# A change to a kernel

A Trainium2 kernel in Tile for eight cores. Each change is traced through the code before it is run; then its result is given, and at the end why.

## The inputs

From the reference program:

~~~python
D_MODEL = 1024
BATCH = 1
SEQ = 128
DEPTH = 2
DEC_BATCH = 1
DEC_SEQ = 1024
PAST_LEN = 128
GRID_W = 64
N_EVEN = (DEPTH + 1) // 2
N_ODD = DEPTH // 2
MIX_W = D_MODEL
N_MOD = 6
EPS = 1e-6
MLA_HEADS = D_MODEL // 128
QK_NOPE = 64
QK_ROPE = 32
V_DIM = 64
QK_DIM = QK_NOPE + QK_ROPE
Q_RANK = 3 * D_MODEL // 8
KV_RANK = D_MODEL // 4
ROPE_THETA = 10000.0
Q_BLOCK = 128
GM_GROUPS = 4
GM_CH = D_MODEL // 8
GM_W = GM_GROUPS * GM_CH
CHUNK = 128
CONV_W = D_MODEL // 2
CONV_K = 31
POOL_GROUPS = 4
POOL_CH = D_MODEL // 8
POOL_W = POOL_GROUPS * POOL_CH
POOL_WINDOWS = (2, 4, 8, 16)
D_FF = 11 * D_MODEL // 4
FFN_K = 3
EV_IN = Q_RANK + KV_RANK + QK_ROPE + 2 * GM_W
OD_IN = 2 * CONV_W + POOL_W
kernel_name = "hybrid_diffusion_mla_gmlp_conv_pool_step"
~~~

The reference program's inputs, by name, type and shape, before any split over the cores:

~~~text
x_prompt: bfloat16 [1, 128, 1024]
x_sample: bfloat16 [1, 1024, 1024]
c: bfloat16 [1, 1024]
cache_ckv: bfloat16 [1, 1, 128, 256]
cache_kpe: bfloat16 [1, 1, 128, 32]
c_ctx: bfloat16 [1024]
w_mod: bfloat16 [2, 1024, 6144]
b_mod: bfloat16 [2, 6144]
g_norm_mix: bfloat16 [2, 1024]
g_norm_ffn: bfloat16 [2, 1024]
ev_w_in: bfloat16 [1, 1024, 1696]
ev_g_q: bfloat16 [1, 384]
ev_w_q_up: bfloat16 [1, 384, 768]
ev_g_kv: bfloat16 [1, 256]
ev_w_kv_up: bfloat16 [1, 256, 1024]
ev_g_qn: bfloat16 [1, 96]
ev_g_kn: bfloat16 [1, 96]
ev_g_gv: bfloat16 [1, 4, 128]
ev_w_spatial: bfloat16 [1, 4, 128, 128]
ev_b_spatial: bfloat16 [1, 4, 128]
ev_w_out: bfloat16 [1, 1024, 1024]
od_w_in: bfloat16 [1, 1024, 1536]
od_w_dw: bfloat16 [1, 31, 512]
od_b_dw: bfloat16 [1, 512]
od_g_cn: bfloat16 [1, 512]
od_w_pool: bfloat16 [1, 4, 128, 128]
od_s_pool: bfloat16 [1, 512]
od_w_out: bfloat16 [1, 1024, 1024]
ffn_w_in: bfloat16 [2, 1024, 5632]
ffn_w_dw: bfloat16 [2, 3, 5632]
ffn_b_dw: bfloat16 [2, 5632]
ffn_w_out: bfloat16 [2, 2816, 1024]
~~~

## The kernel

This version passes the check below. Parts that the changes do not touch are left out, as marked.

~~~python
import numpy as np
import ml_dtypes
import concourse.bass as bass
import concourse.tile as tile
from concourse import mybir
BF = mybir.dt.bfloat16
F32 = mybir.dt.float32
F32R = mybir.dt.float32r
ALU = mybir.AluOpType
ACTF = mybir.ActivationFunctionType
AX = mybir.AxisListType
GROUPS = [list(range(8))]
EPS = 1e-6
NL, NX, NT = 128, 16, 144
NK = 160
# ... lines 16 to 46 left out
def kernel(tc, ins, outs, dbg=None):
    nc = tc.nc
    V, S, P, T, SY = nc.vector, nc.scalar, nc.gpsimd, nc.tensor, nc.sync
# ... lines 50 to 65 left out
    def act_set(i):
        S.add_instruction(mybir.InstLoadActFuncSet(name=nc.get_next_instruction_name(), act_func_set_id=i,
                                                   engine=mybir.EngineType.Activation, ins=[], outs=[]))
    cp = es.enter_context(tc.sbuf_pool(name="const", bufs=1))
    PS = {"n": 0}
    def psum_layout(na, nb):
        if "stack" in PS:
            PS["stack"].close()
        PS["stack"] = ExitStack()
# ... lines 75 to 81 stand in the diff
        return PS["pool"].tile([128, w], dt, name=f"pa{cnt[0]}", tag="pa", bufs=PS["na"])
    def p2(dt=F32, w=1024):
        cnt[0] += 1
        return PS["pool"].tile([128, w], dt, name=f"pb{cnt[0]}", tag="pb", bufs=PS["nb"])
    def warm(rhs, n):
        ps = p1()
        for i in range(n):
            T.matmul(ps[:, 0:512], ident[:], rhs, start=True, stop=True)
    def t_(pool, shape, dt, name):
        return pool.tile(shape, dt, name=name)
# ... lines 92 to 96 left out
    def ag(dst, src, out_t, pat="R p f -> S p R f"):
        with tc.collective(replica_groups=GROUPS, shared_outs=[out_t], sems=1) as cc:
            (r,) = cc.sems
            inc = cc.remote_dma_broadcast_einops(dst, src, remote_sem=r, repeat=pat)
            cc.wait_inc(r, inc, acquire=[out_t])
    def rs(dst, src):
        with tc.collective(replica_groups=GROUPS, shared_outs=[dst], shared_ins=[src], sems=1) as cc:
            (r,) = cc.sems
            inc = cc.remote_dma_broadcast_einops(dst, src, remote_sem=r, reduce="R p S f -> S p f", op=ALU.add)
            cc.wait_inc(r, inc, acquire=[dst], acquire_for_writing=[src])
    AC = nc.scalar
    fl = lambda k: ins[k][tuple(slice(None) for _ in ins[k].shape)].flatten().rearrange("(r f) -> r f", f=128)
    ev = ExitStack()
    ep = ev.enter_context(tc.sbuf_pool(name="ev", bufs=1))
    def cpt(shape, dt, name, tag):
        return cp.tile(shape, dt, name=name, tag=tag, bufs=1)
    crow = t_(cp, [16, 128], BF, "crow")
    AC.dma_start(out=crow[0:8, :], in_=ins["c"][:, :].flatten().rearrange("(r f) -> r f", f=128))
    AC.dma_start(out=crow[8:16, :], in_=ins["c_ctx"][:].rearrange("(r f) -> r f", f=128))
    ident = t_(cp, [128, 128], BF, "ident")
    AC.dma_start(out=ident[:], in_=id_d[:, :])
    xlat = t_(ep, [128, 1024], BF, "xlat")
    AC.dma_start(out=xlat[:], in_=ins["x_sample"][0])
    xctx = t_(ep, [16, 1024], BF, "xctx")
    AC.dma_start(out=xctx[:], in_=ins["x_prompt"][0])
    act_set(LNEXP)
    wmA = t_(ep, [128, 8, 256], BF, "wmA")
    SY.dma_start(out=wmA[:], in_=ins["w_mod"][0, :, bass.ds(pid * 256, 256)].rearrange("(k p) c -> p k c", p=128))
    vrow = t_(ep, [128, 128], BF, "vrow")
    P.memset(vrow[:], 0.0)
    w_in = cpt([128, 8, 1696], BF, "ev_w_in_s", "big0")
    wi_src = ins["ev_w_in"][0].rearrange("(k p) c -> p k c", p=128)
    SY.dma_start(out=w_in[:, :, 384:672], in_=wi_src[:, :, 384:672])
    brow = t_(ep, [96, 128], BF, "brow")
    SY.dma_start(out=brow[:], in_=fl("b_mod"))
    for k, a, b in (("g_norm_mix", 0, 16), ("ev_g_q", 44, 47), ("ev_g_kv", 47, 49), ("ev_g_gv", 63, 67)):
        SY.dma_start(out=vrow[a:b, :], in_=fl(k))
    SY.dma_start(out=vrow[61:62, 0:96], in_=ins["ev_g_qn"][:, :])
    SY.dma_start(out=vrow[62:63, 0:96], in_=ins["ev_g_kn"][:, :])
    SY.dma_start(out=w_in[:, :, 0:384], in_=wi_src[:, :, 0:384])
    ckrow = t_(ep, [16, 288], BF, "ckrow")
    SY.dma_start(out=ckrow[:, 0:256], in_=ins["cache_ckv"][0, 0])
    SY.dma_start(out=ckrow[:, 256:288], in_=ins["cache_kpe"][0, 0])
    w_kvu = t_(ep, [128, 2, 1024], BF, "w_kvu")
    SY.dma_start(out=w_kvu[:], in_=ins["ev_w_kv_up"][0].rearrange("(k p) c -> p k c", p=128))
    permf = t_(ep, [96, 96], F32, "permf")
    SY.dma_start(out=permf[:], in_=pm_d[:, :])
# ... lines 144 to 146 left out
    SY.dma_start(out=ropec[64:96, :], in_=cs_d[0:32, bass.ds(pid * 128, 128)])
    SY.dma_start(out=ropes[64:96, :], in_=cs_d[32:64, bass.ds(pid * 128, 128)])
    w_qu = ep.tile([128, 3, 768], BF, name="w_qu", tag="w_qu", bufs=1)
    SY.dma_start(out=w_qu[:], in_=ins["ev_w_q_up"][0].rearrange("(k p) c -> p k c", p=128))
    SY.dma_start(out=w_in[:, :, 1184:1696], in_=wi_src[:, :, 1184:1696])
    SY.dma_start(out=w_in[:, :, 672:1184], in_=wi_src[:, :, 672:1184])
    wmB = cpt([128, 8, 512], BF, "wmB", "big1")
    SY.dma_start(out=wmB[:], in_=ins["w_mod"][0, :, bass.ds(pid * 512 + 2048, 512)].rearrange("(k p) c -> p k c", p=128))
    wsrow = t_(ep, [128, 4, 128], BF, "wsrow")
    SY.dma_start(out=wsrow[:], in_=ins["ev_w_spatial"][0].rearrange("g p q -> p g q"))
    wsrx = t_(ep, [16, 4, 128], BF, "wsrx")
    SY.dma_start(out=wsrx[:], in_=ins["ev_w_spatial"][0, :, bass.ds(pid * 16, 16), :].rearrange("g p q -> p g q"))
    bsrow = t_(ep, [1, 4, NT], BF, "bsrow")
    SY.dma_start(out=bsrow[:, :, 0:128], in_=ins["ev_b_spatial"][0:1])
    SY.dma_start(out=bsrow[:, :, 128:NT], in_=ins["ev_b_spatial"][0:1, :, bass.ds(pid * 16, 16)])
    gvb = t_(ep, [128, 512], BF, "gvb")
    SY.dma_start(out=gvb[:], in_=ins["ev_g_gv"][:, :, :].flatten().partition_broadcast(128))
    vrow2 = t_(ep, [32, 128], BF, "vrow2")
    P.memset(vrow2[:], 0.0)
    for k, a, b in (("g_norm_ffn", 0, 16), ("od_b_dw", 16, 20), ("od_g_cn", 20, 24), ("od_s_pool", 24, 28)):
        SY.dma_start(out=vrow2[a:b, :], in_=fl(k))
    fw = {}
    frow = t_(ep, [8, 2, 384], BF, "frow")
    P.memset(frow[:], 0.0)
    def load_ffn_in(l):
        fw[l] = [cpt([128, 8, 704], BF, f"fw_in{l}", "fw_in"), None]
        for s in range(2):
            SY.dma_start(out=fw[l][0][:, :, s * 352:(s + 1) * 352],
                         in_=ins["ffn_w_in"][l, :, bass.ds(pid * 352 + s * 2816, 352)].rearrange("(k p) c -> p k c", p=128))
    def load_ffn_out(l):
        fw_out = cpt([128, 3, 1024], BF, f"fw_out{l}", "fw_out")
        fw[l][1] = fw_out
        SY.dma_start(out=fw_out[:, 0:2, :], in_=ins["ffn_w_out"][l, bass.ds(pid * 352, 256), :].rearrange("(k p) c -> p k c", p=128))
        SY.dma_start(out=fw_out[0:96, 2, :], in_=ins["ffn_w_out"][l, bass.ds(pid * 352 + 256, 96), :])
    for l in range(2):
        for s_ in range(2):
            SY.dma_start(out=frow[s_ * 4:s_ * 4 + 3, l, 0:352], in_=ins["ffn_w_dw"][l, :, bass.ds(pid * 352 + s_ * 2816, 352)])
            SY.dma_start(out=frow[s_ * 4 + 3:s_ * 4 + 4, l, 0:352], in_=ins["ffn_b_dw"][l:l + 1, bass.ds(pid * 352 + s_ * 2816, 352)])
    dwrow = t_(ep, [124, 128], BF, "dwrow")
    SY.dma_start(out=dwrow[:], in_=ins["od_w_dw"][0].rearrange("k (c f) -> (k c) f", f=128))
    scr = t_(cp, [1, 64], BF, "scr")
    scrf = t_(cp, [1, 64], F32, "scrf")
    ngate = [0]
    def gate_load(ap):
        ngate[0] += 1
        t = scrf if ap.dtype == F32 else scr
        SY.dma_start(out=t[0:1, ngate[0]:ngate[0] + 1], in_=ap)
# ... lines 194 to 213 stand in the diff
    V.memset(one32[:], 1.0 / 1024)
    def transpose_rows(src, n, cols, name, dt=F32):
        ps = p1(BF, 1024)
        T.transpose(ps[0:cols, 0:n], src, ident[0:n, 0:n])
        out = t_(cp, [128, n], dt, name)
        V.tensor_copy(out[0:cols, :], ps[0:cols, 0:n])
        return out
    cT = transpose_rows(crow[:], 16, 128, "cT")
    V.tensor_copy(perm[:], permf[:])
    sc32 = t_(cp, [128, 16], F32, "sc32")
    S.activation(sc32[:], cT[:], ACTF.Exp, scale=-1.0)
    V.tensor_scalar(sc32[:], sc32[:], 1.0, None, ALU.add)
    V.reciprocal(sc32[:], sc32[:])
    V.tensor_tensor(sc32[:], sc32[:], cT[:], ALU.mult)
    scb = t_(cp, [128, 2, 16], BF, "scb")
# ... lines 229 to 231 left out
    def mod_part(w, nt, dst):
        ps = p1()
        for i in range(nt):
            for k in range(8):
                T.matmul(ps[:, i * 4:i * 4 + 4], w[:, k, i * 128:(i + 1) * 128], sview[:, k], start=(k == 0), stop=(k == 7))
        V.tensor_reduce(dst.unsqueeze(2), ps[:, 0:nt * 4].rearrange("p (x h) -> p x h", h=2), AX.X, ALU.add)
    msA = t_(cp, [128, 4], F32, "msA")
    mod_part(wmA, 2, msA[:])
    mA = t_(cp, [128, 8, 4], F32, "mA")
    ag(mA[:], msA[:], mA[:])
    vt2 = {}
    def bias_mods(m, nt, b0):
        m = m.rearrange("p r (i c) -> p r i c", c=2)
        V.tensor_tensor(m, m, bT[:, b0:b0 + 8 * nt].rearrange("p (r i) -> p r i", r=8).unsqueeze(3).broadcast_to([128, 8, nt, 2]), ALU.add)
    coef = {}
    gates = {}
    def mkcoef(nm, l, shift, scale, gains):
        A = t_(cp, [128, 8, 2], F32, f"A{nm}{l}")
        V.scalar_tensor_tensor(out=A[:], in0=scale, scalar=1.0,
# ... lines 251 to 264 stand in the diff
    def late_mods_l1b():
        bias_mods(m1g[:], 6, 48)
        V.tensor_copy(mC[:, 32:80].rearrange("p (r i) c -> p r (i c)", r=8), m1g[:])
        m = mC[:, 32:80]
        gates[1, 2] = m[:, 16:24]
        gates[1, 5] = m[:, 40:48]
# ... lines 271 to 278 stand in the diff
        mkcoef("ffn", 0, m[:, 8:16], m[:, 16:24], vt2[0][:, 0:8])
    gate = lambda l, j: gates[l, j]
    xT = t_(cp, [128, 8, NT], F32, "xT")
    for b in range(2):
        ps = p1(BF, 1024)
        for i in range(4):
            d = b * 4 + i
            T.transpose(ps[:, i * NT:i * NT + 128], xlat[:, d * 128:(d + 1) * 128], ident[:])
            T.transpose(ps[:, i * NT + 128:(i + 1) * NT], xctx[:, d * 128:(d + 1) * 128], ident[0:16, 0:16])
# ... lines 288 to 290 left out
    def w_(shape, dt, tag):
        nrm[0] += 1
        return cur["wp"].tile(shape, dt, name=f"w{nrm[0]}_{tag}", tag=tag)
    epst = {}
    for v in (EPS, 256 * EPS, 384 * EPS, 128 * EPS, 96 * EPS, 512 * EPS):
        e = cp.tile([128, 1], F32, name=f"eps{len(epst)}")
        V.memset(e[:], v)
        epst[v] = e
    def rsqrt(out, in_, bias):
        S.activation(out, in_, ACTF.Ln, bias=bias)
        S.activation(out, out, ACTF.Exp, scale=-0.5)
    def rstd_of(sq_list, n, lhs, M, deps, mean=True, tag="rstd"):
        ps = p1()
        for i, (s_, l_) in enumerate(zip(sq_list, lhs)):
            T.matmul(ps[0:M, 0:n], l_, s_, start=(i == 0), stop=(i == len(sq_list) - 1))
        r = w_([128, n], F32, tag)
        rsqrt(r[0:M, :], ps[0:M, 0:n], epst[deps][0:M])
        return r
# ... lines 309 to 312 left out
    st = Stat()
    def stat_begin():
        st.ps = p1()
        st.sq = w_([128, 8, NT], BF, "sq")
    def stat_chunks(d0, n):
        S.activation(st.sq[:, d0:d0 + n], xT[:, d0:d0 + n], ACTF.Square)
        for d in range(d0, d0 + n):
            T.matmul(st.ps[:, 0:NT], one32[:], st.sq[:, d], start=(d == 0), stop=(d == 7))
    def stat_end():
        r = w_([128, NT], F32, "rstd")
        rsqrt(r[:], st.ps[:, 0:NT], epst[EPS][:])
        return r
    def xnorm(xn, r, d0, n):
        V.tensor_tensor(xn[:, d0:d0 + n], xT[:, d0:d0 + n], r[:].unsqueeze(1).broadcast_to([128, n, NT]), ALU.mult)
# ... lines 327 to 341 left out
        V.scalar_tensor_tensor(out=o[:, 0:128], in0=src_ap[:, 0:128], scalar=g[:, d, 0:1], in1=xT[:, d, 0:128], op0=ALU.mult, op1=ALU.add)
        V.scalar_tensor_tensor(out=o[:, 128:NT], in0=src_ap[:, 128:NT], scalar=g[:, d, 1:2], in1=xT[:, d, 128:NT], op0=ALU.mult, op1=ALU.add)
# ... lines 344 to 350 left out
    bT = transpose_rows(brow[:], 96, 128, "bT")
# ... lines 352 to 362 left out
    def zmm(ps, c0, M, n0=0, n1=NT, both=True):
        rhs = [h]
        n = len(rhs) * 8
        i = 0
        for k in range(8):
            for hh in rhs:
                T.matmul(ps, w_in[:, k, c0:c0 + M], hh[:, k, n0:n1], start=(i == 0), stop=(i == n - 1))
                i += 1
# ... lines 371 to 377 left out
    ckv = t_(ep, [128, 2, NK], BF, "ckv")
    ckvl = t_(ep, [128, 2, NT], BF, "ckvl")
    kpe = t_(ep, [96, NK], F32, "kpe")
# ... lines 381 to 395 left out
        V.scalar_tensor_tensor(out=ckv32[:, i], in0=pskv[:, i * NT:(i + 1) * NT], scalar=gkv[:, i:i + 1], in1=rk[:], op0=ALU.mult, op1=ALU.mult)
    V.tensor_copy(ckv[:, :, 0:NT], ckv32[:])
    V.tensor_tensor(ckvl[:], ckv32[:], ckv[:, :, 0:NT], ALU.subtract)
    psq = p1()
    for i in range(3):
        zmm(psq[:, i * NT:(i + 1) * NT], i * 128, 128)
    sqq = w_([128, 3, NT], BF, "sqq")
    S.activation(sqq[:].rearrange("p i t -> p (i t)"), psq[:, 0:3 * NT], ACTF.Square)
    rq = rstd_of([sqq[:, i] for i in range(3)], NT, [ones[:]] * 3, 128, 384 * EPS)
    qc32 = w_([128, 3, NT], F32, "xn")
    for i in range(3):
        V.scalar_tensor_tensor(out=qc32[:, i], in0=psq[:, i * NT:(i + 1) * NT], scalar=gq[:, i:i + 1], in1=rq[:], op0=ALU.mult, op1=ALU.mult)
# ... lines 408 to 411 left out
    def khat_scale(out_ap, in_ap, sc, r_ap):
        V.scalar_tensor_tensor(out=out_ap, in0=in_ap, scalar=sc, in1=r_ap, op0=ALU.mult, op1=ALU.mult)
    def head_groups(width):
# ... lines 415 to 417 left out
        while i < 8:
            res.append((i, min(per, 8 - i)))
            i += per
        return res
    qT = t_(ep, [128, 8, NT], F32R, "qT")
    kT = t_(ep, [128, 8, NK], F32R, "kT")
    P.memset(qT[96:128].bitcast(F32), 0.0)
    P.memset(kT[96:128].bitcast(F32), 0.0)
    P.memset(kT[96:97].bitcast(F32), 1.0)
    vr = t_(ep, [128, 8, 64], BF, "vr")
    vxr = t_(ep, [64, 8, 32], BF, "vxr")
# ... lines 429 to 431 left out
    psv = p1()
    for k in range(2):
        T.matmul(psv[:, 0:512], ckv[:, k, 0:128], w_kvu[:, k].rearrange("p (h c) -> p h c", c=128)[:, :, 64:128], start=(k == 0), stop=(k == 1))
    S.copy(vs[:].rearrange("p h c -> p (h c)"), psv[:])
    vxs = t_(ep, [64, 8, 32], BF, "vxs")
    psv2 = p1()
    for hh in range(8):
        for k in range(2):
            T.matmul(psv2[0:64, hh * 32:(hh + 1) * 32], w_kvu[:, k, hh * 128 + 64:hh * 128 + 128], ckv[:, k, 128:NK], start=(k == 0), stop=(k == 1))
    S.copy(vxs[:].rearrange("p h c -> p (h c)"), psv2[0:64, 0:256])
    ks = cpt([96, 8, NK], F32R, "ks", "big3")
# ... lines 443 to 448 stand in the diff
        nrm[0] += 1
        return cur["wp"].tile(shape, dt, name=f"w{nrm[0]}_{tag}", tag=tag, bufs=2)
    class Grp:
        pass
    def st_a(isk, h0, nh, ps):
        g = Grp()
        g.isk, g.h0, g.nh, g.ps, g.w = isk, h0, nh, ps, (NK if isk else NT)
        n = g.n = nh * g.w
        g.sq = wq([96, 480], BF, "sqh")
        if isk:
            P.tensor_copy(g.sq[64:96, 0:n].rearrange("p (h t) -> p h t", t=NK), sqp[64:96, :].unsqueeze(1).broadcast_to([32, nh, NK]))
            for hh in range(nh):
                c0 = (h0 + hh) * 128
                for k in range(2):
                    T.matmul(ps[0:64, hh * NK:(hh + 1) * NK], w_kvu[:, k, c0:c0 + 64], ckv[:, k], start=(k == 0), stop=False)
                for k in range(2):
                    T.matmul(ps[0:64, hh * NK:hh * NK + NT], w_kvu[:, k, c0:c0 + 64], ckvl[:, k], start=False, stop=(k == 1))
            S.activation(g.sq[0:64, 0:n], ps[0:64, 0:n], ACTF.Square)
        else:
            for hh in range(nh):
                i = 0
                for k in range(3):
                    for src in (qc, qcl):
                        T.matmul(ps[0:96, hh * NT:(hh + 1) * NT], w_qu[:, k, (h0 + hh) * 96:(h0 + hh + 1) * 96], src[:, k], start=(i == 0), stop=(i == 5))
                        i += 1
            S.activation(g.sq[:, 0:n], ps[0:96, 0:n], ACTF.Square)
        return g
    def st_b(g):
        n, h0, nh, ps = g.n, g.h0, g.nh, g.ps
        psr = p1()
        T.matmul(psr[0:96, 0:n], ones[0:96, 0:96], g.sq[:, 0:n], start=True, stop=True)
# ... lines 480 to 487 stand in the diff
        g.t = ks if g.isk else qs
        g.m1 = wq([96, 3, 128], F32, "ropem1")
        P.tensor_tensor(g.m1[64:96, 0:nh], g.t[64:96, h0:h0 + nh, 0:128].bitcast(F32),
                        ropec[64:96].unsqueeze(1).broadcast_to([32, nh, 128]), ALU.mult)
    def st_c(g):
        h0, nh = g.h0, g.nh
        ps = p1()
        T.matmul(ps[0:96, 0:nh * 128], perm[:], g.t[0:96, h0:h0 + nh, 0:128], start=True, stop=True)
        m2 = wq([96, 3, 128], F32, "ropem2")
        V.tensor_tensor(m2[64:96, 0:nh], ps[64:96, 0:nh * 128].rearrange("p (h t) -> p h t", t=128),
                        ropes[64:96].unsqueeze(1).broadcast_to([32, nh, 128]), ALU.mult)
        V.tensor_tensor(g.t[64:96, h0:h0 + nh, 0:128], g.m1[64:96, 0:nh], m2[64:96, 0:nh], ALU.add)
    seq = ExitStack()
    seq.enter_context(in_order(ET.PE, ET.DVE))
    vg = w_([128, 512], F32, "vg")
# ... lines 503 to 516 stand in the diff
            if i == 0:
                psvl = p1()
            for k in range(4 * i, 4 * i + 4):
                T.matmul(psvl[:], h[:, k, 0:128], w_in[:, k, 1184:1696], start=(k == 0), stop=(k == 7))
        if i == 2:
            S.copy(vg[:], psvl[:])
            psvx = p1()
            for g in range(4):
# ... lines 525 to 533 stand in the diff
            incs.append((sm_, cc.remote_dma_broadcast_einops(dst, src, remote_sem=sm_, rearrange="R p S f -> S p R f"), dst))
        for sm_, inc, dst in incs:
            cc.wait_inc(sm_, inc, acquire=[dst])
    fT = {}
    def ffn_taps(l):
        for j in range(3):
            ps = p1(BF, 1024)
            T.transpose(ps[:, 0:8], frow[:, l, j * 128:(j + 1) * 128], ident[0:8, 0:8])
# ... lines 542 to 548 stand in the diff
    def diag_fill(c, eng, ks_):
        d = DG[c]
        for k in ks_:
            w = dwT[:, k * 4 + c:k * 4 + c + 1]
            if eng == "A":
                S.activation(d[:, k], ident[:], ACTF.Copy, scale=w)
            else:
                V.tensor_scalar(d[:, k], ident[:], w, None, ALU.mult)
    def diag_fill_pool(c, a, n):
# ... lines 558 to 570 stand in the diff
        T.transpose(psw[:, 512 + g * 16:512 + (g + 1) * 16], wsrx[:, g], ident[0:16, 0:16])
    wsT = t_(ep, [128, 4, 144], BF, "wsT")
    V.tensor_copy(wsT[:, :, 0:128], psw[:, 0:512].rearrange("p (g t) -> p g t", g=4))
    V.tensor_copy(wsT[:, :, 128:144], psw[:, 512:576].rearrange("p (g t) -> p g t", g=4))
    psd = p1(BF, 1024)
    T.transpose(psd[:, 0:124], dwrow[:], ident[0:124, 0:124])
    V.tensor_scalar(dwT[:], psd[:, 0:124], 0.5, None, ALU.mult)
    ffn_taps(0)
    ffn_taps(1)
    vt2[0] = transpose_rows(vrow2[:], 32, 128, "vT2")
    gvs = t_(cp, [128, 4], F32, "gvs")
    V.tensor_scalar(gvs[:], vT[:, V_GV:V_GV + 4], 128.0 ** 0.5, None, ALU.mult)
# ... lines 583 to 596 stand in the diff
    for g in range(4):
        S.activation(vg2[:], vg[:, g * 128:(g + 1) * 128], ACTF.Square, accum_out=vss[:, g:g + 1])
    S.activation(vss[:], vss[:], ACTF.Ln, scale=1.0 / 128, bias=epst[EPS][:])
    S.activation(vss[:], vss[:], ACTF.Exp, scale=-0.5)
    vn = t_(ep, [128, 4, 128], BF, "vn")
    P.tensor_copy(va[:, 0:8, 0:64], vr[:])
    for g in range(4):
        S.activation(vg[:, g * 128:(g + 1) * 128], vg[:, g * 128:(g + 1) * 128], ACTF.Copy, scale=vss[:, g:g + 1])
        P.tensor_tensor(vn[:, g], vg[:, g * 128:(g + 1) * 128], gvb[:, g * 128:(g + 1) * 128], ALU.mult)
    vxc = t_(ep, [64, 2, 8, 16], BF, "vxc")
    V.tensor_copy(vxc[:], vxr[:].rearrange("p r (a t) -> p a r t", a=2))
    pst = p1(BF, 1024)
    for a in range(2):
        T.transpose(pst[:, a * 64:(a + 1) * 64], vxc[:, a].rearrange("p r t -> p (r t)"), ident[0:64, 0:64])
    V.tensor_copy(va[:, 8:10, 0:64], pst[:, 0:128].rearrange("p (a c) -> p a c", a=2))
    kx = t_(ep, [128, 2, 128], F32R, "kx")
    qx = t_(ep, [128, 128], F32R, "qx")
    P.memset(qx[96:128].bitcast(F32), 0.0)
    nmx = t_(ep, [128, 9, 97], BF, "nmx")
    P.memset(nmx[:], 0.0)
# ... lines 617 to 621 left out
    ql = lambda q: qT[:, q, 0:128] if q < 8 else qx[:]
    def max_ctx(b):
        qi = blocks[b]
        pc = p1()
        for i, q in enumerate(qi):
# ... lines 627 to 630 left out
    def max_lat(q, mid=None):
        ps = p2()
# ... lines 633 to 638 left out
    def max_row(b):
        qi = blocks[b]
        pr = p1()
        for i, q in enumerate(qi):
            T.matmul(pr[0:97, i * 128:(i + 1) * 128], nmx[:, q], ident[:], start=True, stop=True)
        if b < 4:
            S.copy(qT[96:97, qi[0]:qi[0] + 2, 0:128], pr[96:97, 0:256].rearrange("p (a t) -> p a t", a=2))
# ... lines 646 to 648 left out
    def exp_tile(b, i0):
# ... lines 650 to 654 left out
        rhs = qT[:, 2 * b:2 * b + 2, 0:128] if lat else qx[:]
        ps = p1()
# ... lines 657 to 659 left out
        S.activation(pT[b][:, i0:i0 + m, 0:n], ps[:, 0:m * n].rearrange("p (a t) -> p a t", a=m), ACTF.Exp)
    pso = {}
    def pv(b, q):
        kl = klist if b < 4 else [(kx[:, 0], va[:, 8])]
        if q == 0:
            pso[b] = p1()
        for i, (kk, vv) in enumerate(kl):
            T.matmul(pso[b][:, q * 65:q * 65 + 65], pT[b][:, i, q * 128:(q + 1) * 128], vv, start=(i == 0), stop=(i == len(kl) - 1))
    def pv_out(b):
# ... lines 669 to 671 left out
        V.reciprocal(rec[:, 0:nq].unsqueeze(2), pv3[:, :, 64:65])
        dst = os_[:, 2 * b:2 * b + nq] if b < 4 else osx[:].unsqueeze(1)
        V.tensor_tensor(dst, pv3[:, :, 0:64], rec[:, 0:nq].unsqueeze(2).broadcast_to([128, nq, 64]), ALU.mult)
    vxt = t_(ep, [128, 4, 8, 16], BF, "vxt")
    vnx = t_(ep, [128, 4, 128], BF, "vnx")
    gmo = t_(ep, [128, 4, NT], BF, "gmo")
    def gate_ctx():
        psx = p1(BF, 1024)
        for g in range(4):
            T.transpose(psx[:, g * 128:(g + 1) * 128], vxt[:, g].rearrange("p r t -> p (r t)"), ident[:])
        V.tensor_copy(vnx[:], psx[:, 0:512].rearrange("p (g c) -> p g c", g=4))
    def gate_mix():
        pss = p2()
        for g in range(4):
            o = (g // 2) * 512 + (g % 2) * NT
            if g % 2 == 0:
                T.matmul(pss[:, o:o + 2 * NT], ones[0:1, :], bsrow[:, g:g + 2], start=True, stop=False)
            T.matmul(pss[:, o:o + 128], vn[:, g], wsT[:, g, 0:128], start=False, stop=False)
            T.matmul(pss[:, o + 128:o + NT], vnx[:, g], wsT[:, g, 128:144], start=False, stop=(g % 2 == 1))
        return pss
    diag_tile(0, cp, "big3")
    diag_tile(1, cp, "big4")
    def gather_ctx():
        V.tensor_copy(kx[:].rearrange("p a (r t) -> p a r t", r=8), kT[:, :, 128:NK].rearrange("p r (a t) -> p a r t", a=2).bitcast(F32))
        V.tensor_copy(qx[0:96].rearrange("p (r t) -> p r t", r=8), qT[0:96, :, 128:NT].bitcast(F32))
        max_ctx(0)
    P.tensor_copy(vxt[:], exa[:, :, 0:64].rearrange("p r (g t) -> p g r t", g=4))
    BANKS = ((0, 1, 2), (3, 4, 5), (6, 7))
    def proj_bank(bk, ps, wk, xs, ks_):
        for j, d in enumerate(bk):
            for n_, k in enumerate(ks_):
                T.matmul(ps[:, j * NT:(j + 1) * NT], wk(k)[:, d * 128:(d + 1) * 128], xs(k), start=(n_ == 0 and j == 0), stop=False)
    ab = (lambda k: w_oa[:, k], lambda k: gmo[:, k - 4], range(4, 8))
    max_lat(0, gather_ctx)
    max_lat(1)
    max_ctx(1)
    max_lat(2)
    max_row(0)
    for b in range(4):
        diag_fill_pool(0, 4 * b, 4)
        exp_tile(b, 0)
        exp_tile(b, 2)
        if b == 3:
# ... lines 715 to 735 left out
    prb = [p2()]
    proj_bank(BANKS[0], prb[0], *ab)
# ... lines 738 to 743 left out
    def residual3(l, j, bk, reg):
        g, d0, n = gate(l, j), bk[0], len(bk)
        for d in bk:
            V.scalar_tensor_tensor(out=xT[:, d, 0:128], in0=reg[d][:, 0:128], scalar=g[:, d, 0:1], in1=xT[:, d, 0:128], op0=ALU.mult, op1=ALU.add)
        m = w_([128, 3, 16], F32, "rctx")
        V.tensor_tensor(m[:, 0:n], reg["all", d0].rearrange("p (d t) -> p d t", t=NT)[:, :, 128:NT],
                        g[:, d0:d0 + n, 1:2].broadcast_to([128, n, 16]), ALU.mult)
        V.tensor_tensor(xT[:, d0:d0 + n, 128:NT], m[:, 0:n], xT[:, d0:d0 + n, 128:NT], ALU.add)
    def regions(banks):
        r = {}
        for bk, ps in zip(BANKS, banks):
            r["all", bk[0]] = ps[:, 0:len(bk) * NT]
            for i, d in enumerate(bk):
                r[d] = ps[:, i * NT:(i + 1) * NT]
        return r
# ... lines 759 to 772 stand in the diff
    psn = p2(BF, 2048)
    cko = t_(ep, [128, 3, 128], BF, "cko")
    P.tensor_copy(cko[:, 0:2].rearrange("p i (r t) -> p i r t", r=8), exa[:, :, 64:96].rearrange("p r (i t) -> p i r t", i=2))
    P.tensor_copy(cko[:, 2].rearrange("p (r t) -> p r t", r=8), exa[:, :, 96:112])
    for i in range(3):
        T.transpose(psn[:, i * 128:(i + 1) * 128], cko[:, i], ident[:])
    cknew = t_(ep, [128, 384], BF, "cknew")
    S.copy(cknew[:], psn[:, 0:384])
    SY.dma_start(out=outs[2][0, 0], in_=cknew[:, 0:256])
    SY.dma_start(out=outs[3][0, 0], in_=cknew[:, 256 + 64:256 + 96])
    atr = t_(ep, [128, 8, 64], BF, "atr")
    atx = t_(ep, [16, 8, 64], BF, "atx")
    with tc.collective(replica_groups=GROUPS, shared_outs=[atr[:], atx[:]], sems=2) as cc:
        i0 = cc.remote_dma_broadcast_einops(atr[:], os_[:], remote_sem=cc.sems[0], rearrange="R p S f -> S p R f")
        i1 = cc.remote_dma_broadcast_einops(atx[:], osx[:], remote_sem=cc.sems[1], rearrange="R (S p) f -> S p R f")
        cc.wait_inc(cc.sems[0], i0, acquire=[atr[:]])
        cc.wait_inc(cc.sems[1], i1, acquire=[atx[:]])
    att = t_(ep, [128, 4, NT], BF, "att")
    for q in range(2):
        psa = p1(BF, 1024) if q else psn[:, 1024:2048]
        for i in (2 * q, 2 * q + 1):
            o = (i % 2) * NT
            T.transpose(psa[:, o:o + 128], atr[:, 2 * i:2 * i + 2].rearrange("p h c -> p (h c)"), ident[:])
            T.transpose(psa[:, o + 128:o + NT], atx[:, 2 * i:2 * i + 2].rearrange("p h c -> p (h c)"), ident[0:16, 0:16])
# ... lines 797 to 812 stand in the diff
        for q in range(2):
            SY.dma_start(out=ow_oa[:, 2 * q:2 * q + 2], in_=oo_src[:, 2 * q:2 * q + 2])
            SY.dma_start(out=ow_ob[:, 2 * q:2 * q + 2], in_=oo_src[:, 4 + 2 * q:6 + 2 * q])
        SY.dma_start(out=ow_p[:], in_=ins["od_w_pool"][0].rearrange("g c d -> c g d"))
        SY.dma_start(out=rct[:], in_=rc_d[bass.ds(pid, 1), :].squeeze(0).partition_broadcast(128))
# ... lines 818 to 825 left out
    def ffn(l, sink, region):
        hall = [ot([128, 8, 2 * NT], BF, f"hall{l}_{i}", f"hall{i}") for i in range(4)]
        r = stat_end()
        xn = w_([128, 8, NT], F32, "xn")
        hb = w_([128, 8, NT], BF, "h")
        with in_order(ET.DVE), tc.collective(replica_groups=GROUPS, shared_outs=[t[:] for t in hall], sems=4) as cc:
            for i in range(4):
                xnorm(xn, r, 2 * i, 2)
                modulate(hb, xn, l, "ffn", 2 * i, 2)
                inc = cc.remote_dma_broadcast_einops(hall[i][:], hb[:, 2 * i:2 * i + 2].rearrange("p d t -> p (d t)"), remote_sem=cc.sems[i], repeat="R p f -> S p R f")
            for i in range(4):
                cc.wait_inc(cc.sems[i], inc, acquire=[hall[i][:]])
        act_set(SILU)
        if l == 0:
            gate_load(hall[3][0:1, 7, 0:1])
            load_mix_out()
        with in_order(ET.PE, ET.DVE):
            if l == 0:
                late_mods_l1()
            warm(wm1[:, 0, 0:512] if l == 0 else st.sq[:, 4:8].rearrange("p d t -> p (d t)")[:, 0:512], 16)
        region.close()
        if l == 0:
            diag_tile(2, opool, "diag2")
            diag_tile(3, opool, "diag3")
            for a, n in ((16, 5), (21, 5), (26, 5)):
                diag_fill_pool(0, a, n)
            diag_fill_pool(1, 0, 6)
            with tc.issue_after(last_mod[0].ins):
# ... lines 854 to 856 left out
        psum_layout(2, 3)
        hv = lambda k: hall[k // 2][:].rearrange("p r (d t) -> p r d t", t=NT)[:, :, k % 2]
        def mm(psl, psx, j, s_, k, parts=(0, 1, 2), st=None, sp=None):
            M = 128 if j < 2 else 96
            c0 = s_ * 352 + j * 128
            wl = fw[l][0][:, k, c0:c0 + M]
            for hf in parts:
# ... lines 864 to 867 left out
                else:
                    T.matmul(psx[0:M, 0:128], wl, hv(k)[:, :, 128:NT], start=(k == 0 if st is None else st), stop=(k == 7 if sp is None else sp))
        def taps(psl, psx, j, s_, cuts=(0, 1024)):
            M = 128 if j < 2 else 96
            f = fT[l, j]
            zt = w_([128, 1152], F32, f"zt{s_}")
            def piece(pz, o, a, n, lo, hi):
                z = zt[0:M, o + a:o + a + n]
                S.activation(z, pz[0:M, a:a + n], ACTF.Identity, bias=f[0:M, s_ * 4 + 3:s_ * 4 + 4], scale=f[0:M, s_ * 4 + 1:s_ * 4 + 2])
                l_, h_ = (0 if lo else 1), (n if hi else n - 1)
                V.scalar_tensor_tensor(out=z[:, l_:], in0=pz[0:M, a + l_ - 1:a + n - 1], scalar=f[0:M, s_ * 4:s_ * 4 + 1], in1=z[:, l_:], op0=ALU.mult, op1=ALU.add)
                V.scalar_tensor_tensor(out=z[:, 0:h_], in0=pz[0:M, a + 1:a + 1 + h_], scalar=f[0:M, s_ * 4 + 2:s_ * 4 + 3], in1=z[:, 0:h_], op0=ALU.mult, op1=ALU.add)
# ... lines 880 to 883 left out
        def silu(zg, j):
            M = 128 if j < 2 else 96
            sg = w_([128, 1152], BF, "sg")
            S.activation(sg[0:M], zg[0:M], ACTF.Silu)
            return sg
        def glu(sg, zu, j):
            M = 128 if j < 2 else 96
            P.tensor_tensor(acts[0:M, j], sg[0:M], zu[0:M], ALU.mult)
        def last_u(h0, h1, zg, j):
            M = 96
            f = fT[l, j]
# ... lines 895 to 931 left out
        for j in (1, 2):
            for s_ in range(2):
                if s_ == 1 and j == 2:
                    h0, h1 = p2(), p2()
# ... lines 936 to 958 left out
        def ctx_out(b):
            if b == 0:
                ctxp.append(p2())
            for d in range(4 * b, 4 * b + 4):
                for j in range(3):
                    M = 128 if j < 2 else 96
# ... lines 965 to 973 left out
        def wo(d, j):
            M = 128 if j < 2 else 96
# ... lines 976 to 990 left out
        with in_order(ET.PE, ET.DVE), tc.collective(replica_groups=GROUPS, shared_outs=[t[:] for t in rcv] + sink.shared(), sems=nsem) as cc:
# ... lines 992 to 1000 left out
            def send(i):
                if i < 2:
                    ctx_copy(i)
                incs.append(cc.remote_dma_broadcast_einops(rcv[i][:], part[i][:].rearrange("p s d t -> p s (d t)"), remote_sem=cc.sems[i], rearrange="R p S f -> S p R f"))
# ... lines 1005 to 1109 left out
        V.scalar_tensor_tensor(out=b1(cv, b), in0=b1(th, b), scalar=1.0, in1=psa[:, b * 512:b * 512 + 2 * NT], op0=ALU.add, op1=ALU.mult)
# ... lines 1111 to 1160 left out
    V.tensor_tensor(s2[:, :, 0:173], s1[:, 1:4, 0:173], s1[:, 1:4, 2:175], ALU.add)
    V.tensor_tensor(s3[:, :, 0:169], s2[:, 1:3, 0:169], s2[:, 1:3, 4:173], ALU.add)
    V.tensor_tensor(s4[:, :, 0:161], s3[:, 1:2, 0:161], s3[:, 1:2, 8:169], ALU.add)
# ... lines 1164 to 1166 left out
    for g, sx in enumerate((s1, s2, s3, s4)):
# ... lines 1168 to 1171 left out
    def conv_end(c):
        ps = psc[c]
# ... lines 1174 to 1177 left out
        for (a, b_, oo) in ((0, 128, 0), (128, NT, 224)):
            S.activation(cvo[:, c, a:b_], ps[:, oo:oo + b_ - a], ACTF.Identity, bias=bcol)
        S.activation(sqc[:, c], cvo[:, c], ACTF.Square)
# ... lines 1181 to 1184 left out
    for q in range(2):
        ps = p2()
# ... lines 1187 to 1193 left out
    def cat_norm():
        ps = p2()
        for c in range(4):
            T.matmul(ps[:, 0:NT], ones[:], sqc[:, c], start=(c == 0), stop=(c == 3))
        rsqrt(rcn[:], ps[:, 0:NT], epst[512 * EPS][:])
        act_set(SILU)
        for q in range(2):
            V.tensor_tensor(cvo[:, 2 * q:2 * q + 2], cvo[:, 2 * q:2 * q + 2], rcn[:].unsqueeze(1).broadcast_to([128, 2, NT]), ALU.mult)
            S.activation(cat[:, 2 * q:2 * q + 2], cvo[:, 2 * q:2 * q + 2], ACTF.Silu)
    prc = []
    for bk in BANKS:
        prc.append(p1())
        proj_bank(bk, prc[-1], wk1, lambda k: cat[:, k], range(4, 8))
        if not bk[0]:
            cat_norm()
    act_set(LNEXP)
    dump("cat", cat[:])
    proj_last(1, regions(prc), wk1, lambda k: cat[:, k], range(4))
    dump("x3", xT[:])
    finall = cpt([128, 4, 8, 256], BF, "finall", "big0")
    fin = [finall[:, i] for i in range(4)]
    finx = cpt([16, 8, 1024], BF, "finx", "big1")
    xoall = opool.tile([128, 4, 256], BF, name="xo", tag="diag3", bufs=1)
    xo = [xoall[:, i] for i in range(4)]
    xox = opool.tile([16, 1024], BF, name="xox", tag="diag2", bufs=1)
    class EndSink:
# ... lines 1220 to 1230 left out
        def done(self, l, i, d0, nd, cc):
            pt = p1(BF, 1024)
            for d in range(d0, d0 + nd):
                T.transpose(pt[:, (d - d0) * 128:(d - d0 + 1) * 128], self.xb[:, d, 0:128], ident[:])
                T.transpose(pt[0:16, 512 + (d - d0) * 128:512 + (d - d0 + 1) * 128], self.xb[:, d, 128:NT], ident[:])
# ... lines 1236 to 1247 left out
        SY.dma_start(out=outs[1][0, :, i * 256:(i + 1) * 256].rearrange("(r p) d -> p r d", p=128), in_=fin[i])
    SY.dma_start(out=outs[0][0].rearrange("(r p) d -> p r d", p=16), in_=finx[:])
# ... lines 1250 to 1252 left out
~~~

## The check

Each version is built for the chip and then run in the instruction-level simulator with its race detector on. The run must end, and the outputs must be finite and agree with the reference within bounds. A version can fail by a data race, a semaphore race, a deadlock, NaN or inf, wrong values, a read of memory that it has not written, or a refusal by the build. The simulator fills memory that was never written with NaN and refuses most reads of bytes that still belong to an earlier tile. Tile gives a tile its slot at its first write; tiles of one tag take their slots in the order in which the code first writes them, while other ready work may be reordered; a deadlock over slots is found when the kernel is built.

## Change 1, to the kernel above

~~~diff
--- before.py
+++ after.py
@@ -75,7 +75,7 @@
         PS["n"] += 1
         PS["pool"] = PS["stack"].enter_context(tc.psum_pool(name=f"ps{PS['n']}", bufs=1))
         PS["na"], PS["nb"] = na, nb
-    psum_layout(4, 2)
+    psum_layout(8, 0)
     cnt = [0]
     def p1(dt=F32, w=512):
         cnt[0] += 1
@@ -194,20 +194,25 @@
     wm1 = cpt([128, 8, 768], BF, "wm1", "big2")
     w_oa = t_(ep, [128, 8, 1024], BF, "w_oa")
     def late_loads():
-        gate_load(qT[0:1, 7, 0:1].bitcast(F32))
+        gate_load(vxr[0:1, 7, 0:1])
         src = ins["ev_w_out"][0].rearrange("(h p) c -> p h c", p=128)
         for q in range(4):
             SY.dma_start(out=w_oa[:, 2 * q:2 * q + 2], in_=src[:, 2 * q:2 * q + 2])
-            if q >= 1:
-                gate_load(w_oa[0:1, 2 * q - 2, 0:1])
+        gate_load(qT[0:1, 7, 0:1].bitcast(F32))
         m1 = ins["w_mod"][1, :, bass.ds(pid * 768, 768)].rearrange("(k p) c -> p k c", p=128)
         SY.dma_start(out=wm1[:, 0:4], in_=m1[:, 0:4])
-        gate_load(w_oa[0:1, 6, 0:1])
         SY.dma_start(out=wm1[:, 4:8], in_=m1[:, 4:8])
         gate_load(wm1[0:1, 0, 0:1])
         load_ffn_in(0)
         gate_load(wm1[0:1, 4, 0:1])
         load_ffn_out(0)
+        gate_load(fw[0][0][0:1, 7, 0:1])
+        ow_in = cpt([128, 8, 1536], BF, "ow_in", "big0")
+        oi_src = ins["od_w_in"][0].rearrange("(k p) c -> p k c", p=128)
+        for q in range(4):
+            SY.dma_start(out=ow_in[:, 2 * q:2 * q + 2], in_=oi_src[:, 2 * q:2 * q + 2])
+            gate_load(fw[0][1][0:1, 0, 0:1] if q == 0 else ow_in[0:1, 2 * q - 2, 0:1])
+        return ow_in
     ones = t_(cp, [128, 128], BF, "ones")
     V.memset(ones[:], 1.0)
     one32 = t_(cp, [128, 128], BF, "one32")
@@ -251,14 +256,9 @@
                                in1=gains.unsqueeze(2).broadcast_to([128, 8, 2]), op0=ALU.add, op1=ALU.mult)
         coef[nm, l] = (A, shift)
     dwT = t_(cp, [128, 124], F32, "dwT")
-    msB = t_(cp, [128, 8], F32, "msB")
     ms1 = t_(cp, [128, 12], F32, "ms1")
     m1g = t_(cp, [128, 8, 12], F32, "m1g")
-    mB = t_(cp, [128, 8, 8], F32, "mB")
     mC = t_(cp, [128, 96, 2], F32, "mC")
-    def late_mods_a():
-        mod_part(wmB, 4, msB[:])
-        ag(mB[:], msB[:], mB[:])
     def late_mods_l1():
         mod_part(wm1, 6, ms1[:])
         ag(m1g[:], ms1[:], m1g[:])
@@ -271,8 +271,8 @@
         mkcoef("mix", 1, m[:, 0:8], m[:, 8:16], vT[:, V_GM + 8:V_GM + 16])
         mkcoef("ffn", 1, m[:, 24:32], m[:, 32:40], vt2[0][:, 8:16])
     def late_mods_b():
-        bias_mods(mB[:], 4, 16)
-        V.tensor_copy(mC[:, 0:32].rearrange("p (r i) c -> p r (i c)", r=8), mB[:])
+        V.tensor_tensor(mC[:, 0:32].rearrange("p (r i) c -> p r i c", r=8), exa[:, :, 112:128].bitcast(F32).rearrange("p r (i c) -> p r i c", c=2),
+                        bT[:, 16:48].rearrange("p (r i) -> p r i", r=8).unsqueeze(3).broadcast_to([128, 8, 4, 2]), ALU.add)
         m = mC[:, 0:32]
         gates[0, 2] = m[:, 0:8]
         gates[0, 5] = m[:, 24:32]
@@ -443,6 +443,8 @@
     qs = cpt([96, 8, NT], F32R, "qs", "big4")
     gkn = t_(cp, [128, 1], F32, "gkn")
     V.tensor_scalar(gkn[:], vT[:, V_KN:V_KN + 1], 96.0 ** 0.5, None, ALU.mult)
+    kpeg = t_(ep, [96, NK], F32, "kpeg")
+    P.tensor_scalar(kpeg[64:96], kpe[64:96], gkn[64:96], None, ALU.mult)
     sqp = w_([96, NK], BF, "sqp")
     S.activation(sqp[64:96, :], kpe[64:96, :], ACTF.Square)
     def wq(shape, dt, tag):
@@ -480,8 +482,8 @@
         r = wq([96, 480], F32, "r96")
         rsqrt(r[:, 0:n], psr[0:96, 0:n], epst[96 * EPS][0:96])
         if g.isk:
-            khat_scale(ks[64:96, h0:h0 + nh], kpe[64:96, :].unsqueeze(1).broadcast_to([32, nh, NK]), gkn[64:96],
-                       r[64:96, 0:n].rearrange("p (h t) -> p h t", t=NK))
+            P.tensor_tensor(ks[64:96, h0:h0 + nh], kpeg[64:96, :].unsqueeze(1).broadcast_to([32, nh, NK]),
+                            r[64:96, 0:n].rearrange("p (h t) -> p h t", t=NK), ALU.mult)
             khat_scale(ks[0:64, h0:h0 + nh].rearrange("p h t -> p (h t)"), ps[0:64, 0:n], gkn[0:64], r[0:64, 0:n])
         else:
             khat_scale(qs[:, h0:h0 + nh].rearrange("p h t -> p (h t)"), ps[0:96, 0:n], vT[0:96, V_QN:V_QN + 1], r[0:96, 0:n])
@@ -503,14 +505,12 @@
     vx32 = w_([128, 64], F32, "vx32")
     grps = []
     specs = [(True, 0, 3), (True, 3, 3), (True, 6, 2), (False, 0, 3), (False, 3, 3), (False, 6, 2)]
-    big = None
+    psu = []
     for i in range(8):
-        if i < 6:
-            if i % 2 == 0:
-                big = p2()
-            grps.append(st_a(*specs[i], big[:, (i % 2) * 512:(i % 2 + 1) * 512]))
         if 1 <= i < 7:
             st_b(grps[i - 1])
+        if i < 6:
+            grps.append(st_a(*specs[i], p1()))
         if i >= 2:
             st_c(grps[i - 2])
         if i < 2:
@@ -525,9 +525,10 @@
                 zmm(psvx[:, g * 16:(g + 1) * 16], 1184 + g * 128, 128, 128, NT, both=False)
         if i == 3:
             S.copy(vx32[:], psvx[:, 0:64])
-    psu = p2()
-    for g in range(4):
-        zmm(psu[:, (g // 2) * 512 + (g % 2) * NT:][:, 0:NT], 672 + g * 128, 128, both=False)
+        if i >= 6:
+            psu.append(p1())
+            for g in (2 * i - 12, 2 * i - 11):
+                zmm(psu[-1][:, (g % 2) * NT:(g % 2 + 1) * NT], 672 + g * 128, 128, both=False)
     with tc.collective(replica_groups=GROUPS, shared_outs=[kT[0:96], qT[0:96], vr[:], vxr[:]], sems=4) as cc:
         incs = []
         for sm_, (dst, src) in zip(cc.sems, ((vr[:], vs[:]), (vxr[:], vxs[:]), (kT[0:96], ks[:]), (qT[0:96], qs[:]))):
@@ -542,7 +543,7 @@
             f = t_(cp, [128, 8], F32, f"fT{l}_{j}")
             V.tensor_copy(f[:], ps[:, 0:8])
             fT[l, j] = f
-    late_loads()
+    ow_in = late_loads()
     DG = []
     def diag_tile(c, pool, tag):
         DG.append(pool.tile([128, 31, 128], BF, name=f"diag{c}", tag=tag, bufs=1))
@@ -558,13 +559,17 @@
         w = dwT[:, 4 * a + c:4 * (a + n - 1) + c + 1:4]
         P.tensor_tensor(DG[c][:, a:a + n], ident[:].unsqueeze(1).broadcast_to([128, n, 128]),
                         w.unsqueeze(2).broadcast_to([128, n, 128]), ALU.mult)
-    late_mods_a()
+    exs = t_(ep, [128, 128], BF, "exs")
+    msB = exs[:, 112:128].bitcast(F32)
+    mod_part(wmB, 4, msB)
     act_set(GELU)
     S.activation(vg[:], vg[:], ACTF.Gelu_apprx_tanh)
     S.activation(vx32[:], vx32[:], ACTF.Gelu_apprx_tanh)
     u = t_(ep, [128, 4, NT], BF, "u")
-    S.activation(u[:].rearrange("p (b i) t -> p b (i t)", b=2), psu[:].rearrange("p (b f) -> p b f", b=2)[:, :, 0:2 * NT], ACTF.Gelu_apprx_tanh)
+    for q in range(2):
+        S.activation(u[:, 2 * q:2 * q + 2].rearrange("p i t -> p (i t)"), psu[q][:, 0:2 * NT], ACTF.Gelu_apprx_tanh)
     act_set(LNEXP)
+    psum_layout(4, 2)
     psw = p1(BF, 1024)
     for g in range(4):
         T.transpose(psw[:, g * 128:(g + 1) * 128], wsrow[:, g], ident[:])
@@ -583,14 +588,13 @@
     sqx = w_([128, 64], BF, "sqx")
     S.activation(sqx[:], vx32[:], ACTF.Square)
     rvx = rstd_of([sqx[:]], 64, [ones[:]], 128, 128 * EPS, tag="rvx")
-    exs = t_(ep, [128, 112], BF, "exs")
     P.memset(exs[:, 96:112], 0.0)
     P.tensor_copy(exs[:, 64:96].rearrange("p (i t) -> p i t", i=2), ckv[:, :, 128:NT])
     P.tensor_copy(exs[64:96, 96:112], kpe[64:96, 128:NT])
     for g in range(4):
         P.tensor_scalar(vx32[:, g * 16:(g + 1) * 16], vx32[:, g * 16:(g + 1) * 16], gvs[:, g:g + 1], None, ALU.mult)
     P.tensor_tensor(exs[:, 0:64], vx32[:], rvx[:, 0:64], ALU.mult)
-    exa = t_(ep, [128, 8, 112], BF, "exa")
+    exa = t_(ep, [128, 8, 128], BF, "exa")
     ag(exa[:], exs[:], exa[:])
     vg2 = w_([128, 128], F32, "vg2")
     vss = w_([128, 4], F32, "vss")
@@ -759,14 +763,13 @@
     def proj_last(l, reg, wk, xs, ks_):
         stat_begin()
         with in_order(ET.PE):
-            for i, bk in enumerate(BANKS):
+            for bk in BANKS:
                 for d in bk:
                     for n_, k in enumerate(ks_):
                         T.matmul(reg[d], wk(k)[:, d * 128:(d + 1) * 128], xs(k), start=False, stop=(n_ == 3 and d == bk[-1]))
+            for bk in BANKS:
                 residual3(l, 2, bk, reg)
-                if i:
-                    stat_chunks(BANKS[i - 1][0], 3)
-            stat_chunks(6, 2)
+                stat_chunks(bk[0], len(bk))
     for bk in BANKS[1:]:
         prb.append(p1())
         proj_bank(bk, prb[-1], *ab)
@@ -797,16 +800,9 @@
         (V.tensor_copy, S.copy)[q](att[:, 2 * q:2 * q + 2].rearrange("p i t -> p (i t)"), psa[:, 0:2 * NT])
     dump("att", att[:])
     proj_last(0, regions(prb), lambda k: w_oa[:, k], lambda k: att[:, k], range(4))
-    ow_in = cpt([128, 8, 1536], BF, "ow_in", "big0")
     ow_oa = cpt([128, 4, 1024], BF, "ow_oa", "big1")
     ow_ob = cpt([128, 4, 1024], BF, "ow_ob", "big2")
-    oi_src = ins["od_w_in"][0].rearrange("(k p) c -> p k c", p=128)
     oo_src = ins["od_w_out"][0].rearrange("(k p) c -> p k c", p=128)
-    gate_load(atr[0:1, 7, 0:1])
-    for q in range(4):
-        SY.dma_start(out=ow_in[:, 2 * q:2 * q + 2], in_=oi_src[:, 2 * q:2 * q + 2])
-        if q >= 1:
-            gate_load(ow_in[0:1, 2 * q - 2, 0:1])
     ow_p = t_(cp, [128, 4, 128], BF, "ow_p")
     rct = t_(cp, [128, 576], F32, "rct")
     def load_mix_out():
~~~

### Trace

1. Hunks in order.
 - `psum_layout(8, 0)`: tag `pa` has eight banks, `pb` none.
 - `late_loads`: gates moved; `ow_in` (tag `big0`) is loaded here and returned.
 - `msB`, `mB`, `late_mods_a` removed.
 - `late_mods_b` reads `exa[:, :, 112:128].bitcast(F32)`.
 - New `kpeg`; a Pool product writes `ks[64:96]`.
 - Head loop: `st_b` before `st_a`, one `p1` per group; `psu` becomes two `p1` tiles in trips 6 and 7.
 - `exs` and `exa` grow to 128 columns, `msB` is a view of `exs`; Gelu is split; `psum_layout(4, 2)` comes later.
 - `proj_last`: matmuls of all banks first, then residuals and statistics.
 - The late `ow_in` load is removed.

2. PSUM size. A `pa` tile is 512 × 4 = 2048 B or, in BF, 1024 × 2 = 2048 B, one bank each. Eight make 16 KiB, all of PSUM. Is `p2` called while `nb` is 0? The printed calls were `big` and `psu`, both replaced; the next ones (`max_lat`, `gate_mix`) come after `psum_layout(4, 2)`. Some earlier lines are left out, and nothing printed points to a `p2` there.

3. Head loop by hand.
 - i=0: `st_a(0)` takes bank ps0, then `psvl` is taken and filled with k=0..3.
 - i=1: `st_b(0)` takes psr, reads ps0 and `g.sq`; `st_a(1)` takes ps1; `psvl` gets k=4..7.
 - i=2: `st_b(1)`, `st_a(2)`, `st_c(0)`, then `S.copy(vg[:], psvl[:])` frees `psvl`, and `psvx` is taken.
 - i=6: `st_b(5)`, no `st_a`, `st_c(4)`, `psu[0]`.
 - i=7: `st_c(5)`, `psu[1]`.

 Does any PE instruction wait for a bank whose reader needs later PE work? About five tiles are live at once; each ps is read by the `st_b` one trip later, psr by `rsqrt`, the `st_c` tile by the `m2` product. Every reader depends on earlier PE work only, so `in_order(ET.PE, ET.DVE)` has no cycle here.

4. Tags with two slots. `sqh`: trip i frees sq(i-1) in `st_b` before `st_a(i)` writes sq(i). `ropem1`: m1(i-1) is written while m1(i-2) waits for `st_c(i-2)` in the same trip: two tiles, two slots. m1(i-3) was read in trip i-1. No third is needed.

5. Accumulation in `psu`. For i=6, g is 0 and 1; for i=7, 2 and 3. `(g % 2) * NT` gives columns 0:144 and 144:288. Two groups share a bank, and the Trainium skill's page on PSUM says a `first_mm` clears bits, not data, over the bank. Group 0 has reached k=7 before group 1 starts, so nothing of group 0 accumulates afterwards. Gelu reads `psu[q][:, 0:2 * NT]` into `u[:, 2*q:2*q+2]`, 288 columns in matching order.

6. Pool change at `psum_layout(4, 2)`. Which old tiles are still read? Among others, `psu` by the two Gelus, `psvx` by the copy to `vx32`, the `mod_part` bank by its reduce: all issued before the call. `psw` is first written after it, and must wait for those releases. Their readers need no later PE instruction.

7. `kpeg`. Pool reads `kpe[64:96]` and `gkn[64:96]`, written before, and writes `kpeg[64:96]`. The new product reads `kpeg` and `r[64:96]`, both SBUF, so the ban on PSUM for GpSimd is not touched; `r` comes from `rsqrt` on ScalarE. Shapes are [32, nh, 160] throughout. The value is kpe·gkn·r as before. The output is F32R, the dtype `ks` had for VectorE. Pool writes partitions 64:96, VectorE 0:64; `g.m1` and the `perm` matmul read `g.t` afterwards through tracked dependencies. The Trainium skill does not say anything of a Pool write in F32R; a small doubt remains.

8. `late_loads`. `vxr[0:1, 7, 0:1]` is BF and goes to `scr`; it is written by the collective placed before the call. `fw[0][0]` and `fw[0][1]` are set by the two calls just above their gates. `ow_in` takes 8·1536·2 = 24576 B in the `big0` slot of `w_in` (8·1696·2 = 27136 B), which has one buffer. Its first write waits for the last `w_in` reads, the `zmm` of trip 7. The DMAs on SyncE that this PE work needs are all issued earlier, so the queue cannot close a cycle. No printed `zmm` follows. `finall` is the next printed `big0` tile, written after `ow_in`. The name is bound by `ow_in = late_loads()` ahead of any later use; `oi_src` had no other printed reader.

9. Removed gates. They paced loads; `w_oa`, `wm1` and `ow_in` readers depend on the load DMAs themselves through Tile. `ow_oa` and `ow_ob` still follow `wmB` and `wm1` in `big1` and `big2`.

10. Packed `msB`. `exs[:, 112:128]` starts at byte 224, a multiple of 4, and becomes [128, 8] F32. `mod_part(wmB, 4, msB)` reduces 16 columns by pairs to 8. Are all 128 columns of `exs` written before the send? 0:64 by the Pool product, 64:96 by the copy, 96:112 by the memset and then rows 64:96, 112:128 by the reduce. Yes.

11. Reading it back. `exa[:, :, 112:128].bitcast(F32)` has eight rows of 8 values; with c=2 this is [128, 8, 4, 2], matching `mC[:, 0:32]` split as (r i) c and the broadcast `bT[:, 16:48]`. This equals the former add and copy. Could `late_mods_b` run before `exa` exists? Its `mkcoef` needs `vt2[0]`, and from that assignment to `ag(exa...)` every line is printed without a call. The call is therefore later.

12. Is the bit pattern damaged in transit? Source and destination are both BF, so the broadcast casts nothing. Half-words of an fp32 number may look like bf16 NaN patterns; `exa` is read as BF only in 0:112, so no arithmetic sees them. Whether a NaN check looks at DMA payloads by dtype is not settled by the printed lines.

13. `proj_last`. All 32 matmuls into `reg` run, then residual and `stat_chunks` with 3, 3, 2 chunks: d=0 starts and d=7 stops in `st.ps`, a bank of its own. For l=0, `pa` holds two `prb` tiles, `psa` and `st.ps`: four. Residuals read banks whose groups are complete, which loosens the earlier ordering.

14. Space. `kpeg` adds 640 B, `exs` 32, `exa` 256; `msB` and `mB` give back 32 and 256. Growth is 640 B before padding; the total cannot be formed.

15. Weighing. No certain fault was found. The riskiest new access is the fp32 data inside the BF exchange, closed by `.bitcast(F32)` on both sides with no BF read of 112:128; a NaN check on payloads, an F32R Pool write or space are lesser possibilities. The forecast is that it passes.

Verdict before the run: it passes the check (chance of passing: 75 in 100).

### Result

The version produced NaN or inf.

~~~text
concourse.bass_interp.WorkerFailure: Worker process crashed during simulation: 8 (exit code 1)
Worker 8 raised bass_rust.NonfiniteError: exs_756 has 5 nan elements, 0.030517578125%
~~~

## Trying a fix

Step 12 named it and left the check open. `exs_756` is the source `exs[:]`: 5 of 128 × 128 = 16384 BF elements are 0.030517578125%. The send must read the same bytes as F32: each word's high half is then a finite bf16 or `msB`'s own.

~~~diff
--- before.py
+++ after.py
@@ -596,5 +596,6 @@
     P.tensor_tensor(exs[:, 0:64], vx32[:], rvx[:, 0:64], ALU.mult)
     exa = t_(ep, [128, 8, 128], BF, "exa")
-    ag(exa[:], exs[:], exa[:])
+    exaf = exa[:].bitcast(F32)
+    ag(exaf, exs[:].bitcast(F32), exaf)
     vg2 = w_([128, 128], F32, "vg2")
     vss = w_([128, 4], F32, "vss")
~~~

Both sides become F32, 64 words a row, so the bytes and the einops pattern stay. A pair of finite bf16 numbers takes its exponent from the second one and is a finite word; columns 112:128 hold real fp32 sums. No space or semaphore count changes. The risks are an exchange that refuses or mistracks a bitcast view, and a second fault later in the run that the early stop hid. Chance of passing: 80 in 100.

The patched version passed the check.

The run confirms that with both sides of the exchange viewed as F32 the check passes on all its points; it was not run on a chip. The bytes sent and their order are those of the failing version, so the patch only quiets the check. It adds no wait and gives up no part of the change. The feared refusal or mistracking of a bitcast view did not occur. No other printed exchange carries fp32 words as BF.

## Why change 1 failed

The simulator judges finiteness by the dtype of the access, not by what the bytes mean. That rule is read from the message's count over the whole BF tile and from the patched version, which passes with the same bytes viewed as F32. The message names no instruction; likely it is the broadcast's read, since a broadcast with `repeat=` is a push in which each core reads its own source. Before the change `msB` and `mB` were F32 tiles with an `ag` of their own, so no fp32 word was handled as two bf16 numbers.

On a chip only the checker objects: equal dtypes move bits unchanged, and the bf16 reads stop at column 112.

The trace in hindsight. Step 12 stopped short. It asked the right question, "Half-words of an fp32 number may look like bf16 NaN patterns", then left it as "not settled by the printed lines", and step 15 ranked it among "lesser possibilities". Its remark that "no arithmetic sees them" is true of `exa`, but it does not answer a check on the transfer's read of `exs`.

Counting would have given weight to the risk. A low half is a bf16 NaN when its eight exponent bits are ones and its seven fraction bits are not all zero: 254 of 65536 patterns. With 128 × 8 = 1024 low halves per core and evenly spread bits, about 4 are expected, so with eight cores a hit is nearly certain.

Step 15 is false where it calls this access closed "by `.bitcast(F32)` on both sides with no BF read of 112:128": the bitcasts are at the reduce and in `late_mods_b`, while the transfer between them, `ag(exa[:], exs[:], exa[:])`, reads all of `exs[:]` as bf16. The shapes of steps 10 and 11 hold, and the patched version keeps them.

To carry over. When fp32 data is packed into a bf16 tile through a bitcast, check the dtype under which each transfer or other access handles those bytes, and count how many low halves can form bf16 NaN patterns under a simulator that tests by dtype.
